# A change to a kernel

A Trainium2 kernel in raw Bass. Each change is traced through the code before it is run; then its result is given, and at the end why.

## The inputs

From the reference program:

~~~python
D_MODEL = 1024
BATCH = 1
SEQ = 256
DEPTH = 2
GRID_W = 64
CTX_LEN = 256
N_MIXERS = 2
N_HEADS = 16
HEAD_DIM = D_MODEL // N_HEADS
NA_KH = 8
NA_KW = 16
NA_QCB = NA_KW
NA_KCB = 2 * NA_KW
WA_KV_HEADS = 4
WA_GROUPS = N_HEADS // WA_KV_HEADS
WA_WINDOW = 128
WA_BLOCK = 128
D_FF = 2816
FFN_RES = 0.5
ROPE_BASE = 10000.0
N_MOD = 9
ALPHA = (2 * DEPTH) ** 0.25
BETA = (8 * DEPTH) ** -0.25
LN_EPS = 1e-5
NEG_INF = -1e30
N_NA_LAYERS = (DEPTH + 1) // 2
N_WA_LAYERS = DEPTH // 2
SGU_HEADS = 4
SGU_HEAD_DIM = 64
SGU_W = SGU_HEADS * SGU_HEAD_DIM
CHUNK = 128
FNET_GROUPS = 4
FNET_GROUP_DIM = 64
FNET_W = FNET_GROUPS * FNET_GROUP_DIM
MLA_HEADS = 4
QK_NOPE_DIM = 128
QK_ROPE_DIM = 64
QK_DIM = QK_NOPE_DIM + QK_ROPE_DIM
V_DIM = 128
Q_LORA = 256
KV_LORA = 128
MLA_W = MLA_HEADS * V_DIM
Q_BLOCK = 128
ROPE_THETA = 10000.0
OFF_U = 0
OFF_V = OFF_U + SGU_W
OFF_F = OFF_V + SGU_W
OFF_Q = OFF_F + FNET_W
OFF_KV = OFF_Q + Q_LORA
OFF_KR = OFF_KV + KV_LORA
N_EXPERTS = 16
EPS = 1e-6
def setup_inputs(seed=0):
    out = dict(first_inputs(seed))
    for name, value in second_inputs(seed + 1).items():
        if name != "x":
            out[name + "_2"] = value
    return out
def setup_inputs(seed=0):
    import zlib
    import numpy as np
    out = dict(_drawn_inputs(seed))
    spreads = {}
    factors = {'ctx': 3.528,
     'b_mod': 7.356,
     'na_rpb': 8.0,
     'wa_sinks': 8.0,
     'ctx_2': 3.392,
     'b_ada_2': 4.233,
     'sgu_norm_2': 8.0,
     'b_sgu_2': 8.0,
     'q_lora_norm_2': 8.0,
     'kv_lora_norm_2': 8.0,
     'q_norm_2': 8.0,
     'k_norm_2': 8.0}
    for name, (base, spread) in spreads.items():
        noise = np.random.default_rng([zlib.crc32(name.encode()), seed]).standard_normal(out[name].shape)
        drawn = base * np.exp(spread * noise) if base else spread * noise
        out[name] = __import__('jax').numpy.asarray(drawn.astype(out[name].dtype))
    for name, factor in factors.items():
        out[name] = (out[name] * factor).astype(out[name].dtype)
    return out
~~~

## The kernel

This version passes the check below. Parts that the changes do not touch are left out, as marked.

~~~python
from collections import deque
from contextlib import ExitStack, contextmanager
import numpy as np
import concourse.bass as bass
from concourse import mybir
F32 = mybir.dt.float32
F32R = mybir.dt.float32r
ALU = mybir.AluOpType
ACT = mybir.ActivationFunctionType
AXX = mybir.AxisListType.X
ds = bass.ds
P = 128
D = 1024
KD = D // P
S = 256
C = 256
T = S + C
LAT, CTX = slice(0, S), slice(S, T)
# ... lines 19 to 27 left out
HD = 64
# ... lines 29 to 34 left out
RING = 4
# ... lines 36 to 51 left out
UNIT = 1024
# ... lines 53 to 55 left out
N_EXP = 16
# ... lines 57 to 62 left out
    at, out = 0, {}
# ... lines 64 to 74 left out
        at, w = lay[name]
# ... lines 76 to 130 left out
class Counts:
    def __init__(self, sems, start=()):
        self.sems, self.n, self.var, self.last = sems, dict(start), {}, None
    def sem(self, key):
        return self.sems[key.split(":")[0]]
    def value(self, key, more=0):
        return self.n.get(key, 0) + self.var.get(key, 0) + more
    def next(self, key, k=1):
        self.n[key] = self.n.get(key, 0) + k
        return self.sem(key), self.value(key)
    def peek(self, key, more=0):
        return self.sem(key), self.value(key, more)
    def filled(self, b):
        return self.sems[f"bank_ready{b}"], self.value(f"bank_read{b}")
# ... lines 145 to 153 left out
        before = dict(self.n)
# ... lines 155 to 167 left out
SEMS = (
# ... lines 169 to 182 left out
       "slots_ready", "gate_used", "up_used", "silu_ready", "hid_ready", "hid_turned", "kv_ready", "rope_half", "mixed", "gate_root"]
    + [f"expert_full{r}" for r in range(len(RING_SLOTS[1]))]
    + [f"down_used{t}" for t in range(4)]
    + [f"st_done{g}" for g in range(2)]
    + [f"sums_done{c}" for c in range(T // P)]
    + [f"square_sum{c}" for c in range(T // P)]
    + ["consts_in", "consts_made", "root_made", "token_hi", "tokens_split", "place_ready", "place_turned", "oh_ready", "ohw_ready"]
)
def ffn_loops(riders):
    yield "up", 0, 0, 1, 1, None
    for half, (_, nf) in enumerate(HALVES):
        for kind, first, last, ridden in (("up", 1 - half, nf // 2, riders[2 * half]), ("down", 0, KD // 2, riders[2 * half + 1])):
# ... lines 195 to 201 left out
def build(nc, a, out):
    lay, _ = table_layout()
    base = (nc.sbuf_base + 31) // 32 * 32
    top = [base]
    def at(name, shape, dt, offset):
        return nc.alloc_sbuf_tensor_at(name, shape, dt, offset=offset)
# ... lines 208 to 215 left out
    whi = new("whi", [P, RING, UNIT], F32R)
    wlo = new("wlo", [P, RING, UNIT], F32R)
    xin_at = top[0]
    xhi = new("xhi", [P, KD, T], F32R)
    xlo = new("xlo", [P, KD, T], F32R)
    big = top[0]
# ... lines 222 to 229 left out
    small = new("small", [P, 64])
    eps_ln, eps_rms, eps_eps = small[:, 61:62], small[:, 62:63], small[:, 63:64]
    sinks, nsinks = small[:, 8:24], small[:, 24:40]
    KB = 1024
# ... lines 234 to 237 left out
    hlo = at("hlo", [P, 12, T], F32R, big + 24 * KB)
    hm = at("hm", [P, KD, T], F32, big + 48 * KB)
    mrow = at("mrow", [P, MOD_COLS // 4], F32, big + 48 * KB)
    acc = at("acc", [P, 2, MOD_COLS], F32, big + 52 * KB)
    first_row = at("first_row", [P, MOD_COLS // 4], F32, big + 34 * KB)
    ctx_in = at("ctx_in", [P, KD, T], F32, xin_at + 16 * KB)
    aohi = at("aohi", [P, KD, T], F32R, big)
    aolo = at("aolo", [P, KD, T], F32R, big + 16 * KB)
    qW = at("qW", [P, 4, S], F32, big + 32 * KB)
    kW = at("kW", [P, 2, T], F32, big + 36 * KB)
# ... lines 248 to 254 stand in the diff
    vN = at("vN", [P, 2, 4, P], F32, big + 40 * KB)
    vT = at("vT", [P, T], F32, big + 44 * KB)
    probN = at("probN", [P, 2, T], F32, big + 46 * KB)
    pTN = [at(f"pTN{g}", [P, 2, 4 - 2 * g, S], F32, big + o * KB) for g, o in enumerate((50, 58))]
# ... lines 259 to 261 left out
    vtok = at("vtok", [P, 4, 2 * P], F32, big + 8 * KB)
    fd = at("fd", [P, 4, 4 * P], F32, big + 12 * KB)
# ... lines 264 to 273 left out
    pT2 = at("pT2", [P, 2, 4, S], F32, big + 56 * KB)
    gathered = [at(f"gathered{l}", [P, KD, N_EXP, (2 - l) * CAP], F32, big) for l in range(DEPTH)]
    experts = [at(f"experts{r}", [P, EXPERT_UNIT], F32, o) for r, o in enumerate([ring_at + 16 * KB * r for r in range(5)] + [big + 48 * KB, big + 32 * KB, big + 16 * KB])]
# ... lines 277 to 280 left out
    small_at = top[0]
    mod_ring = at("mod_ring", [P, MOD_RING, MOD_COLS], F32, small_at)
# ... lines 283 to 288 stand in the diff
    wukv = new("wukv", [P, D])
    wsgu = new("wsgu", [P, 4, P])
    bsgu = new("bsgu", [P, 2, P])
    wr = new("wr", [P, KD, N_EXP])
    st = at("st", [P, N_EXP // 2, S], F32, small_at)
# ... lines 294 to 306 left out
    def tab(name, *cols):
        at0, w = lay[name]
        return tables[:, at0:at0 + w] if not cols else tables[:, at0 + cols[0]:at0 + cols[1]]
# ... lines 310 to 316 left out
    with ExitStack() as ctx:
        s = {name: ctx.enter_context(nc.semaphore(name)) for name in SEMS}
        bank = [ctx.enter_context(nc.psum_tensor(f"bank{b}", [P, T], F32)) for b in range(8)]
# ... lines 320 to 332 left out
        def mirrored(x):
            v = x.rearrange("p (r c) -> p r c", c=GRID_W)
            steps = [list(d) for d in v.ap]
# ... lines 336 to 349 stand in the diff
        WA_LOADS = [1, 1, 1, 2, 2] + [2 if WA_COMING[n_][0] == "q" else 1 for n_ in sorted(WA_COMING) if WA_COMING[n_][3] == KD]
        def two_heads(j):
            first = j // 4 * 8 + j % 4
            return first, first + 5 - 2 * (j % 2)
        def outputs(x, j):
            tile = j // 4 * 4 + j % 4 // 2
            return x[:, tile:tile + 3:2, LAT]
        def roped(kind, j):
            return kW[:, j, LAT] if kind == "k" else qW[:, j % 4, :]
# ... lines 359 to 380 left out
        def expert_used(l, u):
            p, (kind, i) = u // len(PAIR_UNITS), PAIR_UNITS[u % len(PAIR_UNITS)]
            done = l * N_EXP + 2 * p + i + 1
# ... lines 384 to 390 left out
        def _(sp):
            n = Counts(s)
            unit_no = [0]
            def unit(src, width):
                slot = unit_no[0] % RING
                unit_no[0] += 1
                sp.wait_ge(*n.next("split_ready"))
                kt, cols = src.shape[1], src.shape[2]
                dst = raw[:, slot, 0:kt * cols].rearrange("p (k c) -> p k c", k=kt)
                sp.dma_start(dst, src).then_inc(s[f"raw_full{slot}"], 16)
            def up_down(w_in, w_out, riders, after_three=None):
                wi = w_in.rearrange("(k p) n -> p k n", p=P)
                wo = w_out.rearrange("(k p) n -> p k n", p=P)
                for kind, half, start, times, reps, rider in ffn_loops(riders):
                    f0, nf = HALVES[half]
                    with n.loop(sp, times, dict(split_ready=4 * reps)) as i:
                        for u in range(4 * reps):
# ... lines 408 to 414 left out
                            else:
                                d, part = q // 2, q % 2
                                k0 = f0 + part * (nf // 2)
# ... lines 418 to 443 left out
            for l in range(DEPTH):
# ... lines 445 to 455 left out
                else:
# ... lines 457 to 470 left out
                    for step_no in sorted(WA_COMING):
                        kind, j, first, _ = WA_COMING[step_no]
# ... lines 473 to 512 left out
        def _(pe):
            n = Counts(s, {"split_ready:use": RING, "macs_done": MACS_AHEAD})
            use_no = [0]
            pe.sem_inc(s["units_done"], RING)
# ... lines 517 to 519 left out
            def acquire(b):
                pe.wait_ge(*n.next(f"bank_read{b}:free"))
            def evacuated(b):
                pe.wait_ge(*n.peek(f"bank_read{b}:free", 1))
            def passed():
                pe.sem_inc(s["pe_passed"], 1)
            def unit():
                slot = use_no[0] % RING
                use_no[0] += 1
                pe.wait_ge(*n.next("split_ready:use"))
                return slot
# ... lines 531 to 557 left out
            def product(b, slot, kt, k0, hi, lo, cols, first, last, x_wait=False, done="units_done", w0=0):
                for k in range(kt):
                    if x_wait:
                        pe.wait_ge(*n.next("x_ready"))
                    wh, wl = (w[:, slot, (w0 + k) * P:(w0 + k + 1) * P] for w in (whi, wlo))
                    o = bank[b][:, cols]
                    pe.matmul(o, wh, hi[:, k0 + k, cols], start=(first and k == 0), stop=False)
                    pe.matmul(o, wh, lo[:, k0 + k, cols], start=False, stop=False)
                    mm = pe.matmul(o, wl, hi[:, k0 + k, cols], start=False, stop=(last and k == kt - 1))
                if done:
                    mm.then_inc(s[done], 1)
# ... lines 569 to 636 left out
            def stop_by_halves(tiles, lat_banks, ctx_banks, hi, lo, turn=None):
                slots = []
                for parts, b in zip(tiles, lat_banks):
                    acquire(b)
                    for j, (k0, kt) in enumerate(parts):
                        slots.append(unit())
                        product(b, slots[-1], kt, k0, hi, lo, LAT, j == 0, j == len(parts) - 1,
                                done="half_made" if j == len(parts) - 1 else None)
# ... lines 645 to 660 left out
            def products_by_halves(banks, lat_only=None):
                before = input_tiles(2)
                slots = []
                def tile(b, slot, g, k, last, done):
                    wh, wl = (w[:, slot, k * P:(k + 1) * P] for w in (whi, wlo))
# ... lines 666 to 688 left out
            def up_down(cols, riders, new_cond=False, new_context=False, by_halves=False):
                before = None if by_halves else input_tiles()
                for kind, half, start, times, reps, rider in ffn_loops(riders):
# ... lines 692 to 702 left out
                    if kind == "down" and start == 0:
                        made = n.n.get("hidden_ready", 0)
# ... lines 705 to 755 left out
                    mm = pe.matmul(bank[4][:, c * P:(c + 1) * P], tab("ident")[0:32 * len(tiles), 32 * c:32 * c + 1].broadcast_to([32 * len(tiles), P]),
                                   tmp[0:32 * len(tiles), 0, 0:P], start=True, stop=True, skip_group_check=True)
# ... lines 758 to 773 left out
            slots, begun = {}, {}
            def output_tile(b, k, hi, lo, cols, start=False, stop=False):
                wh, wl = (w[:, begun[b], k * P:(k + 1) * P] for w in (whi, wlo))
# ... lines 777 to 787 left out
            def finish_output(b, ks, hi, lo, cols):
                for k in ks:
                    mm = output_tile(b, k, hi, lo, cols, stop=(k == ks[-1]))
                mm.then_inc(s["units_done"], 1)
                begun.pop(b)
            def neighbourhood():
                def scores(n_):
                    pair, g, tt, nk = step(n_)
                    if g + tt == 0:
                        evacuated(0)
                        evacuated(1)
                    acquire(3)
                    acquire(4)
                    for e in range(2):
                        rows = slice(e * HD, (e + 1) * HD)
                        t = 2 * g + tt
                        pe.matmul(bank[3 + e][:, 0:nk * P], qN[rows, pair % 2, t * P:(t + 1) * P], kN[rows, pair % 2, T - nk * P:T],
                                  start=True, stop=True, skip_group_check=True).then_inc(s["bank_ready4" if e else "score_ready"], 1)
# ... lines 806 to 811 left out
                def turn_probabilities(n_):
                    pair, g, tt, nk = step(n_)
                    for e in range(2):
# ... lines 815 to 818 left out
                        mm.then_inc(s[f"bank_ready{5 + e}"], 1)
# ... lines 820 to 834 left out
                for n_ in range(STEPS):
# ... lines 836 to 838 left out
                    for i in coming_products(n_):
# ... lines 840 to 843 left out
                        wh, wl = (w[:, slots[b], k * P:(k + 1) * P] for w in (whi, wlo))
# ... lines 845 to 847 left out
                        if k == KD - 1:
                            mm.then_inc(s["units_done"], 1)
# ... lines 850 to 857 left out
            def window():
                made = {}
                rope0 = n.n.get("q_ready", 0)
                n.next("q_ready", len(ROPED))
                def scores(n_):
                    j, tt = n_ // 2, n_ % 2
                    if tt == 0:
                        pe.wait_ge(s["q_ready"], rope0 + ROPED.index(("q", j)) + 1)
                    acquire(3)
                    acquire(4)
                    for e in range(2):
                        rows = slice(e * HD, (e + 1) * HD)
                        pe.matmul(bank[3 + e][:, :], qW[rows, j % 4, tt * P:(tt + 1) * P], kW[rows, j // 4, :],
                                  start=True, stop=True, skip_group_check=True).then_inc(s["bank_ready4" if e else "score_ready"], 1)
                def turn(b, kind, j):
                    acquire(b)
                    if kind == "v":
                        for t in range(4):
                            mm = pe.transpose(bank[b][:, t * P:(t + 1) * P], vF[:, t * P:(t + 1) * P], tab("ident"))
# ... lines 877 to 917 stand in the diff
                        evacuated(5)
                        evacuated(6)
                        if j % 2 == 0:
                            acquire(7)
                        for kt in range(4):
                            for e in range(2):
                                rows, to = slice(e * HD, (e + 1) * HD), (e + j) % 2 * HD
                                mm = pe.matmul(bank[7][to:to + HD, e * S:(e + 1) * S], vW[:, j // 4, kt, rows], pTW[:, e, kt, :],
                                               start=(kt == 0), stop=(kt == 3), skip_group_check=True)
# ... lines 927 to 935 stand in the diff
                    for b in range(3):
                        finish_output(b, (KD - 1,), aohi, aolo, cols)
                    for b in (3, 0, 1):
                        acquire(b)
                        product(b, unit(), KD, 0, aohi, aolo, cols, True, True)
# ... lines 941 to 953 left out
            for k in range(KD):
# ... lines 955 to 958 left out
                mm.then_inc(s[f"bank_ready{b}"], 1)
            pe.wait_ge(*n.next("cond_ready"))
            for l in range(DEPTH):
                ctx_too = l < DEPTH - 1
                cols = slice(0, T) if ctx_too else LAT
# ... lines 964 to 966 left out
                if l == 0:
                    products_by_halves(range(3))
# ... lines 969 to 976 stand in the diff
                    layer_norm(cols)
                up_down(cols, RIDERS[2 * l + 1], new_context=l > 0, by_halves=l == 0)
# ... lines 979 to 982 left out
            def small_product(b, pairs, o=slice(0, T), rows=slice(0, P), acq=True, ready=True):
# ... lines 984 to 987 left out
                if ready:
                    mm.then_inc(s[f"bank_ready{b}"], 1)
            for l in range(DEPTH):
# ... lines 991 to 1005 left out
                def spread(side, c):
                    pe.wait_ge(*n.next("inverse_ready"))
                    for hh in range(MLA_HEADS):
                        acquire(4 + hh)
                        if side == 0 and hh < 2:
                            pe.sem_inc(s[f"bank_ready{4 + hh}"], 1)
# ... lines 1012 to 1023 left out
                for i in range(2):
                    acquire(6 + i)
                    for k in range(2):
                        for e in range(2):
# ... lines 1028 to 1030 left out
                            if k == 1:
                                mm.then_inc(s[f"bank_ready{6 + i}" if e else "rope_half"], 1)
# ... lines 1033 to 1055 left out
                for tt in tts:
# ... lines 1057 to 1061 left out
                    mm.then_inc(s[f"bank_ready{b}"], 1)
# ... lines 1063 to 1069 left out
                for half in range(len(tts) // 2):
# ... lines 1071 to 1075 left out
                    mm.then_inc(s[f"bank_ready{6 + half}"], 1)
                into(9)
                steps = list(mla_steps(ctx_too))
                def scores(n_):
                    pair, g, tt, nk, _ = steps[n_]
                    q, keys = slice((2 * g + tt) * P, (2 * g + tt + 1) * P), slice(T - nk * P, T)
                    acquire(3)
                    acquire(4)
                    for e in range(2):
                        pe.matmul(bank[3 + e][:, 0:nk * P], qn[:, 2 * pair + e, q], kn[:, 2 * pair + e, keys], start=True, stop=False,
                                  skip_group_check=True)
                    for e in range(2):
                        rows = slice(e * HD, (e + 1) * HD)
                        pe.matmul(bank[3 + e][:, 0:nk * P], qr[rows, pair, q], kr[rows, pair, keys], start=False, stop=True,
                                  skip_group_check=True).then_inc(s["bank_ready4" if e else "score_ready"], 1)
# ... lines 1091 to 1151 left out
                for n_, (pair, g, tt, nk, last) in enumerate(steps):
# ... lines 1153 to 1164 left out
                    if n_ in MLA_BEGUN[l]:
                        items = MLA_BEGUN[l][n_]
# ... lines 1167 to 1261 left out
                def turn():
                    pe.wait_ge(*n.next("hid_ready", 2))
                    acquire(0)
                    for j in range(4):
                        mm = pe.transpose(bank[0][:, j * P:(j + 1) * P], hid[:, :].rearrange("p (a j) -> p j a", j=4)[:, j, :], tab("ident"))
                    mm.then_inc(s["hid_turned"], 1)
# ... lines 1268 to 1341 left out
        def _(act):
# ... lines 1343 to 1351 left out
            def split():
                if left[0] == 0:
                    return
                left[0] -= 1
                slot = split_no[0] % RING
                split_no[0] += 1
                act.wait_ge(*n.next(f"raw_full{slot}", 16 * (loads.popleft() if loads else 1)))
                act.wait_ge(*n.next("units_done:free"))
                act.activation(whi[:, slot, :], raw[:, slot, :], ACT.Copy).then_inc(*n.mark("hi_ready"))
            def units(k):
                for _ in range(k):
                    split()
                act.wait_ge(*n.next("units_done", k))
# ... lines 1365 to 1421 left out
            def half_root(g):
# ... lines 1423 to 1425 left out
                act.activation(tmp[rows, 0, 0:P], bank[5][rows, 0:P], ACT.Sqrt, bias=eps_ln[rows, :]).then_inc(*n.mark("bank_read5"))
# ... lines 1427 to 1472 left out
            def square_root(cols, eps):
# ... lines 1474 to 1476 left out
                act.activation(tmp[0:rows, 0, 0:P], bank[5][0:rows, 0:P], ACT.Sqrt, bias=eps[0:rows, :]).then_inc(*n.mark("bank_read5"))
# ... lines 1478 to 1485 left out
            def neighbourhood():
                def move(pair, b):
                    if b == 0:
                        act.activation(qN[:, pair % 2, :].rearrange("p (r c) -> p r c", c=GRID_W), mirrored(bank[0][:, :]), ACT.Copy,
                                       scale=HD ** -0.5).then_inc(*n.mark("bank_read0"))
                    elif b == 1:
                        n.next("bank_read1")
                    else:
                        act.activation(vT[:, :], bank[2][:, :], ACT.Copy).then_inc(*n.mark("bank_read2"))
                def exp(n_):
                    nk = step(n_)[3]
                    for e in range(2):
                        x = probN[:, e, 0:nk * P]
                        act.wait_ge(*n.next(f"bank_read{3 + e}"))
                        act.activation(x, x, ACT.Exp, bias=small[:, e:e + 1], scale=-1.0, accum_out=small[:, 2 + e:3 + e]).then_inc(*n.mark("exp_ready"))
# ... lines 1501 to 1505 left out
                for n_ in range(STEPS):
                    pair, g, tt, nk = step(n_)
                    for e in range(2):
                        act.wait_ge(*n.filled(5 + e))
# ... lines 1510 to 1516 left out
                    if n_ % 4 == 3:
                        act.wait_ge(*n.next("out_half"))
                        act.wait_ge(*n.filled(7))
# ... lines 1520 to 1522 left out
                        if n_ + 1 < STEPS:
                            n.next("bank_read5")
            def window():
                def move(kind, j, b):
                    if kind == "q":
                        act.activation(qW[:, j % 4, :], bank[b][:, LAT], ACT.Copy, scale=HD ** -0.5).then_inc(*n.mark(f"bank_read{b}"))
                    else:
                        x = kW[:, j, :] if kind == "k" else vF[:, :]
                        act.activation(x, bank[b][:, :], ACT.Copy).then_inc(*n.mark(f"bank_read{b}"))
# ... lines 1532 to 1560 stand in the diff
                        move(kind, t, "kvq".index(kind))
                    if n_ % 4 == 3:
                        act.wait_ge(*n.next("out_half"))
                        act.wait_ge(*n.filled(7))
# ... lines 1565 to 1571 stand in the diff
                        units(1)
                        n.next(f"bank_read{b}")
                    n.next("units_done", 2)
# ... lines 1575 to 1610 left out
            for l in range(DEPTH):
# ... lines 1612 to 1633 left out
                if l:
                    for b in (4, 5):
                        act.wait_ge(*n.peek(f"bank_read{b}"))
# ... lines 1637 to 1639 left out
                    for k in range(KD):
                        act.wait_ge(*n.next("scaled"))
                        act.activation(hm[:, k, LAT], h[:, k, LAT], ACT.Square, bias=v("ln_b", 5 * KD + k, 1)).then_inc(*n.mark("squared"))
# ... lines 1643 to 1645 left out
            def copy(b, dst, src):
                act.wait_ge(*n.filled(b))
                act.activation(dst, src, ACT.Copy).then_inc(*n.mark(f"bank_read{b}"))
            n.next("h_ready", 7)
            for l in range(DEPTH):
# ... lines 1651 to 1657 left out
                def into(idx, function=ACT.Copy, scale=1.0, squares=None):
# ... lines 1659 to 1663 left out
                    act.activation(kr_raw[:, c] if j == 9 else px[:, j, c], bank[b][:, c], function, scale=scale).then_inc(*n.mark(f"bank_read{b}"))
                def root(b, j, c, eps):
                    act.activation(tmp[:, j, c], bank[b][:, c], ACT.Sqrt, bias=eps).then_inc(*n.mark(f"bank_read{b}"))
# ... lines 1667 to 1670 left out
                act.wait_ge(*n.filled(4))
# ... lines 1672 to 1716 left out
                def exp(n_):
                    nk = steps[n_][3]
                    for e in range(2):
                        act.wait_ge(*n.next("max_ready"))
                        act.activation(prob2[:, e, 0:nk * P], bank[3 + e][:, 0:nk * P], ACT.Exp, bias=small[:, e:e + 1],
                                       accum_out=small[:, 2 + e:3 + e]).then_inc(*n.mark(f"bank_read{3 + e}"))
# ... lines 1723 to 1776 left out
                for k in range(KD):
# ... lines 1778 to 1781 left out
                    for g, b in enumerate(banks):
                        if k % 2:
                            act.activation(gathered[l][:, k, :, g * CAP:(g + 1) * CAP], bank[b][:, :].rearrange("p (e s) -> p e s", s=CAP), ACT.Identity,
                                           bias=gains[:, 2 + g, k:k + 1], scale=gains[:, g, k:k + 1]).then_inc(*n.mark(f"bank_read{b}"))
# ... lines 1786 to 1843 left out
        def _(dve):
# ... lines 1845 to 1852 left out
            def split():
                if left[0] == 0:
                    return
                left[0] -= 1
                slot = split_no[0] % RING
                split_no[0] += 1
                dve.wait_ge(*n.next("hi_ready"))
                dve.tensor_tensor(wlo[:, slot, :], raw[:, slot, :], whi[:, slot, :].bitcast(F32), ALU.subtract)\
                    .then_inc(*n.mark("split_ready"))
            def units(k):
                for _ in range(k):
                    split()
                dve.wait_ge(*n.next("units_done", k))
# ... lines 1866 to 2061 left out
            def reciprocal_root(cols, last_split=False):
                x = tmp[0:cols.stop // 4, 0, 0:P]
                dve.wait_ge(*n.next("bank_read5"))
# ... lines 2065 to 2068 left out
                dve.wait_ge(*n.filled(4))
            def norm_read():
                own()
                dve.sem_inc(*n.mark("bank_read4"))
            def modulated_bias(i, m, shift, scale):
                bias = v("ln_b", i, KD).unsqueeze(2).broadcast_to([P, KD, 2])
                own()
                dve.tensor_tensor(mb[:, :, :], bias, mod[:, MOD_IN[m], scale * KD:(scale + 1) * KD, :], ALU.mult).then_inc(*n.mark("dve"))
# ... lines 2077 to 2079 left out
            def layer_norm(cols, l, j, then=None):
                dve.wait_ge(*n.filled(4))
# ... lines 2082 to 2109 left out
            def neighbourhood():
                def move(pair, b):
                    if b == 1:
                        dve.tensor_copy(kN[:, pair % 2, :], bank[1][:, :]).then_inc(*n.mark("bank_read1"))
                    else:
                        n.next(f"bank_read{b}")
                def values(pair):
                    dve.wait_ge(*n.filled(5))
                    dve.tensor_copy(vN[:, pair % 2, :, :], bank[5][:, :].rearrange("p (t c) -> p t c", c=P)).then_inc(*n.mark("bank_read5"))
                def most(n_):
                    pair, g, tt, nk = step(n_)
                    for e in range(2):
                        dve.wait_ge(*(n.filled(4) if e else n.next("score_ready")))
                        if g + tt == 0:
                            dve.wait_ge(*n.next("bias_ready"))
                        own()
                        dve.tensor_tensor_reduce(probN[:, e, 0:nk * P], bank[3 + e][:, 0:nk * P], bt[pair % 2][:, e, tt, T - nk * P:T] if g == 0
                                                 else bt[pair % 2][:, e, tt, S:T], -1.0, 3.0e38, ALU.add, ALU.min, small[:, e:e + 1])\
                            .then_inc(*n.mark(f"bank_read{3 + e}"))
                def normalise(n_):
                    nk = step(n_)[3]
                    total = small[:, 2:4]
                    dve.wait_ge(*n.next("exp_ready", 2))
                    own()
                    dve.reciprocal(total, total).then_inc(*n.mark("dve"))
                    own()
                    for e in range(2):
                        x = probN[:, e, 0:nk * P]
                        dve.tensor_scalar(x, x, total[:, e:e + 1], None, ALU.mult).then_inc(*n.mark("p_ready"))
# ... lines 2139 to 2144 left out
                for n_ in range(STEPS):
                    pair = n_ // 4
                    for e in range(2):
                        dve.wait_ge(*n.filled(5 + e))
                        n.next(f"bank_read{5 + e}")
                    if n_ + 1 < STEPS:
                        most(n_ + 1)
                        normalise(n_ + 1)
                    for b in tiles_done(n_):
                        units(1)
                        move((n_ + 5) // 4 if n_ >= 3 else 1, b)
                    if n_ % 4 == 3:
                        dve.wait_ge(*n.next("ao_hi"))
                        dve.tensor_tensor(aolo[:, pair, :].rearrange("p (r c) -> p r c", c=GRID_W), mirrored(bank[7][:, :]),
                                          aohi[:, pair, :].bitcast(F32).rearrange("p (r c) -> p r c", c=GRID_W), ALU.subtract)\
                            .then_inc(*n.mark("bank_read7"))
                        if n_ + 1 < STEPS:
                            values(pair + 1)
            def rotate(b, x):
                dve.wait_ge(*n.filled(b))
                own()
                dve.tensor_tensor(tmp[:, 1, LAT], bank[b][:, LAT], tab("sin"), ALU.mult).then_inc(*n.mark(f"bank_read{b}"))
                own()
                dve.tensor_tensor(x, x, tab("cos"), ALU.mult).then_inc(*n.mark("dve"))
                own()
                dve.tensor_tensor(x, x, tmp[:, 1, LAT], ALU.add).then_inc(*n.mark("q_ready"))
            def window():
                def most(n_):
                    j, tt = n_ // 2, n_ % 2
                    if tt == 0:
                        own()
                        first, second = two_heads(j)
                        dve.tensor_copy(masked[:, :, T], nsinks[:, first:second + 1:second - first]).then_inc(*n.mark("dve"))
                    for e in range(2):
                        head = two_heads(j)[e]
                        dve.wait_ge(*(n.filled(4) if e else n.next("score_ready")))
# ... lines 2181 to 2194 stand in the diff
                        rotate(b, roped(kind, j))
                        return
# ... lines 2197 to 2219 stand in the diff
                    if n_ % 4 == 3:
                        dve.wait_ge(*n.next("ao_hi"))
# ... lines 2222 to 2228 stand in the diff
                if stop:
                    for k in range(KD - 2):
                        units(1)
# ... lines 2232 to 2247 left out
            dve.wait_ge(*n.filled(4))
            own()
            dve.tensor_copy(vec[:, :, :], bank[4][:, :].rearrange("p (j c) -> p j c", c=P)).then_inc(*n.mark("bank_read4"))
            own()
            dve.tensor_scalar(nsinks[:, :], sinks[:, :], -1.0, None, ALU.mult).then_inc(*n.mark("vec_ready"))
            for k in range(KD):
                b = 5 + k % 2
                dve.wait_ge(*n.filled(b))
# ... lines 2256 to 2304 left out
            def copy(b, dst, src, key=None):
                dve.wait_ge(*n.filled(b))
# ... lines 2307 to 2310 left out
            for l in range(DEPTH):
# ... lines 2312 to 2321 left out
                dve.wait_ge(*n.next("bank_read4"))
# ... lines 2323 to 2361 left out
                def most(n_):
                    nk = steps[n_][3]
                    for e in range(2):
                        dve.wait_ge(*(n.filled(4) if e else n.next("score_ready")))
                        own()
                        dve.tensor_reduce(small[:, e:e + 1], bank[3 + e][:, 0:nk * P], AXX, ALU.max, negate=True).then_inc(*n.mark("max_ready"))
                def normalise(n_):
                    nk = steps[n_][3]
                    total = small[:, 2:4]
                    for e in range(2):
                        dve.wait_ge(*n.next(f"bank_read{3 + e}"))
                    own()
                    dve.reciprocal(total, total).then_inc(*n.mark("dve"))
                    own()
                    for e in range(2):
                        x = prob2[:, e, 0:nk * P]
                        dve.tensor_scalar(x, x, total[:, e:e + 1], None, ALU.mult).then_inc(*n.mark("p_ready"))
# ... lines 2379 to 2438 left out
                dve.tensor_copy(tmp[0:32 * nt, 0, 0:P], bank[4][0:32 * nt, 0:P]).then_inc(*n.mark("bank_read4"))
# ... lines 2440 to 2475 left out
                dve.tensor_tensor(place, place, taken, ALU.mult).then_inc(*n.mark("place_ready"))
# ... lines 2477 to 2483 left out
                dve.sem_inc(*n.mark("bank_read2"))
# ... lines 2485 to 2645 left out
                    pool.tensor_tensor(tok_lo[x], tok_f[x], tok_hi[x].bitcast(F32), ALU.subtract).then_inc(s["tokens_split"], 1)
# ... lines 2647 to 2669 left out
~~~

## The check

Each version is built for the chip and then run in the instruction-level simulator with its race detector on. The run must end, and the outputs must be finite and agree with the reference within bounds. A version can fail by a data race, a semaphore race, a deadlock, NaN or inf, wrong values, a read of memory that it has not written, or a refusal by the build. The simulator fills memory that was never written with NaN and refuses most reads of bytes that still belong to an earlier tile.

## Change 1, to the kernel above

~~~diff
--- before.py
+++ after.py
@@ -248,7 +248,6 @@
     vF = at("vF", [P, T], F32, big + 40 * KB)
     vW = at("vW", [P, 2, 4, P], F32, big + 42 * KB)
     masked = at("masked", [P, 2, T + 8], F32, big + 46 * KB)
-    probW = at("probW", [P, 2, T + 8], F32, big + 51 * KB)
     pTW = at("pTW", [P, 2, 4, S], F32, big + 56 * KB)
     qN = at("qN", [P, 2, T], F32, big + 32 * KB)
     kN = at("kN", [P, 2, T], F32, big + 36 * KB)
@@ -283,6 +282,7 @@
     first_mod = [at(f"first_mod{i}", [P, KD // 2, MOD_COLS], F32, o) for i, o in enumerate(
         (xin_at, xin_at + 16 * KB, small_at, big + 18 * KB))]
     assert small_at + 16 * KB <= nc.sbuf_usable_end
+    probW = [at(f"probW{i}", [P, 2, T + 8], F32, o) for i, o in enumerate((big + 51 * KB, small_at))]
     bt = [at(f"bt{i}", [P, 2, 2, T], F32, small_at + 8 * KB * i) for i in range(2)]
     assert small_at + 16 * KB <= nc.sbuf_usable_end
     wuq = new("wuq", [P, 2, 768])
@@ -336,14 +336,14 @@
             steps[2][0] = -steps[2][0]
             return bass.AP(v.tensor, v.offset + GRID_W - 1, steps)
         WA_STEPS = 16
-        WA_COMING = {0: ("q", 2, 0, KD), 1: ("q", 3, 0, KD), 2: ("k", 1, 0, KD // 2), 3: ("k", 1, KD // 2, KD), 4: ("q", 4, 0, KD),
-                     5: ("q", 5, 0, KD), 6: ("v", 1, 0, KD // 2), 7: ("v", 1, KD // 2, KD), 9: ("q", 6, 0, KD), 10: ("q", 7, 0, KD)}
-        WA_TURNS = {1: ("q", 2), 2: ("q", 3), 4: ("k", 1), 5: ("q", 4), 6: ("q", 5), 8: ("v", 1), 10: ("q", 6), 11: ("q", 7)}
-        ROPED = [("k", 0), ("q", 0), ("q", 1)] + [x for _, x in sorted(WA_TURNS.items()) if x[0] != "v"]
+        WA_COMING = {-1: ("q", 2, 0, KD), 0: ("q", 3, 0, KD), 1: ("k", 1, 0, KD // 2), 2: ("k", 1, KD // 2, KD), 3: ("q", 4, 0, KD),
+                     4: ("q", 5, 0, KD), 6: ("v", 1, 0, KD // 2), 7: ("v", 1, KD // 2, KD), 8: ("q", 6, 0, KD), 9: ("q", 7, 0, KD)}
+        WA_TURNS = {0: (0, "q", 2), 2: (1, "q", 3), 3: (1, "k", 1), 4: (0, "q", 4), 5: (0, "q", 5), 8: (0, "v", 1), 9: (0, "q", 6), 10: (1, "q", 7)}
+        ROPED = [("k", 0), ("q", 0), ("q", 1)] + [x[1:] for _, x in sorted(WA_TURNS.items()) if x[1] != "v"]
         NA_BEGUN = {27: [(0, k) for k in range(5)], 28: [(0, 5)] + [(1, k) for k in range(3)], 29: [(1, k) for k in range(3, 6)] + [(0, 6)],
                     30: [(1, 6)] + [(2, k) for k in range(3)], 31: [(2, k) for k in range(3, 7)]}
-        WA_BEGUN = {11: [(0, k) for k in (0, 2, 1, 3)], 12: [(1, k) for k in (0, 2, 1, 3)], 13: [(2, k) for k in (0, 2, 1, 3)],
-                    14: [(0, 4), (0, 6), (1, 4), (1, 6)], 15: [(2, 4), (2, 6)]}
+        WA_BEGUN = {10: [(0, k) for k in (0, 2, 1, 3)], 11: [(1, k) for k in (0, 2, 1, 3)], 12: [(2, k) for k in (0, 2, 1, 3)],
+                    13: [(0, 4), (0, 6)], 14: [(1, 4), (1, 6)], 15: [(2, 4), (2, 6)]}
         MLA_BEGUN = ({3: [(0, 2), (0, 3)], 4: [(1, 2), (1, 3)], 5: [(0, 0), (0, 1)], 6: [(1, 0), (1, 1), (0, 4)], 7: [(0, 5), (1, 4), (1, 5)]},
                      {1: [(0, 2), (0, 3)], 2: [(1, 2), (1, 3), (0, 0), (0, 1)], 3: [(1, 0), (1, 1), (0, 4), (0, 5), (1, 4), (1, 5)]})
         MLA_SPLIT = ((3, 5), (1, 2))
@@ -877,41 +877,47 @@
                     else:
                         mm = pe.matmul(bank[b][:, LAT], tab("rot"), roped(kind, j), start=True, stop=True)
                     mm.then_inc(s[f"bank_ready{b}"], 1)
+                def coming(n_):
+                    kind, t, k0, k1 = WA_COMING[n_]
+                    b = "kvq".index(kind)
+                    c = LAT if kind == "q" else slice(0, T)
+                    if k0 == 0:
+                        acquire(b)
+                        slots[b] = unit()
+                    for k in range(k0, k1):
+                        wh, wl = (w[:, slots[b], k * P:(k + 1) * P] for w in (whi, wlo))
+                        pe.matmul(bank[b][:, c], wh, xhi[:, k, c], start=(k == 0), stop=False)
+                        pe.matmul(bank[b][:, c], wh, xlo[:, k, c], start=False, stop=False)
+                        mm = pe.matmul(bank[b][:, c], wl, xhi[:, k, c], start=False, stop=(k == KD - 1))
+                    if k1 == KD:
+                        mm.then_inc(s["units_done"], 1)
+                        made[kind, t] = n.peek(f"bank_read{b}:free", 1)
+                acquire(3)
+                q1 = unit()
+                product(3, q1, KD // 2, 0, xhi, xlo, LAT, True, False, done=None)
                 evacuated(0)
                 turn(4, "k", 0)
                 evacuated(2)
                 turn(5, "q", 0)
                 evacuated(1)
-                turn(6, "v", 0)
-                evacuated(3)
+                turn(7, "v", 0)
+                product(3, q1, KD // 2, KD // 2, xhi, xlo, LAT, False, True, w0=KD // 2)
                 scores(0)
-                turn(5, "q", 1)
+                turn(0, "q", 1)
+                coming(-1)
+                scores(1)
                 for n_ in range(WA_STEPS):
                     j = n_ // 2
                     for e in range(2):
                         pe.wait_ge(*n.next("p_ready"))
                         acquire(5 + e)
                         for kt in range(4):
-                            mm = pe.transpose(bank[5 + e][:, kt * P:(kt + 1) * P], probW[:, e, kt * P:(kt + 1) * P], tab("ident"))
+                            mm = pe.transpose(bank[5 + e][:, kt * P:(kt + 1) * P], probW[n_ % 2][:, e, kt * P:(kt + 1) * P], tab("ident"))
                         mm.then_inc(s[f"bank_ready{5 + e}"], 1)
-                    if n_ + 1 < WA_STEPS:
-                        scores(n_ + 1)
+                    if n_ + 2 < WA_STEPS:
+                        scores(n_ + 2)
                     if n_ in WA_COMING:
-                        kind, t, k0, k1 = WA_COMING[n_]
-                        b = "kvq".index(kind)
-                        c = LAT if kind == "q" else slice(0, T)
-                        if k0 == 0:
-                            acquire(b)
-                            slots[b] = unit()
-                        for k in range(k0, k1):
-                            wh, wl = (w[:, slots[b], k * P:(k + 1) * P] for w in (whi, wlo))
-                            pe.matmul(bank[b][:, c], wh, xhi[:, k, c], start=(k == 0), stop=False)
-                            pe.matmul(bank[b][:, c], wh, xlo[:, k, c], start=False, stop=False)
-                            mm = pe.matmul(bank[b][:, c], wl, xhi[:, k, c], start=False, stop=(k == KD - 1))
-                        if k1 == KD:
-                            mm.then_inc(s["units_done"], 1)
-                        if k1 == KD:
-                            made[kind, t] = n.peek(f"bank_read{b}:free", 1)
+                        coming(n_)
                     if n_ in WA_BEGUN:
                         begin_outputs(WA_BEGUN[n_], aohi, aolo, LAT)
                     if n_ % 2:
@@ -927,9 +933,9 @@
                                 if j % 2 and kt == 3:
                                     mm.then_inc(s["bank_ready7" if e else "out_half"], 1)
                     if n_ in WA_TURNS:
-                        kind, t = WA_TURNS[n_]
+                        b, kind, t = WA_TURNS[n_]
                         pe.wait_ge(*made[kind, t])
-                        turn(6 if kind == "v" else 5, kind, t)
+                        turn(b, kind, t)
             def out_projection(cols):
                 evacuated(7)
                 if cols.stop == T:
@@ -969,8 +975,6 @@
                     neighbourhood()
                 else:
                     products_by_halves(range(2), 2)
-                    acquire(3)
-                    product(3, unit(), KD, 0, xhi, xlo, LAT, True, True)
                     window()
                 out_projection(cols)
                 if l:
@@ -1532,29 +1536,35 @@
                 def exp(n_):
                     for e in range(2):
                         act.wait_ge(*n.next(f"bank_read{3 + e}"))
-                        act.activation(probW[:, e, 0:T + 1], masked[:, e, 0:T + 1], ACT.Exp, bias=small[:, e:e + 1], scale=-1.0,
+                        act.activation(probW[n_ % 2][:, e, 0:T + 1], masked[:, e, 0:T + 1], ACT.Exp, bias=small[:, e:e + 1], scale=-1.0,
                                        accum_out=small[:, 2 + e:3 + e]).then_inc(*n.mark("exp_ready"))
-                units(1)
+                split()
+                act.wait_ge(*n.next("units_done", 3))
                 move("k", 0, 0)
-                n.next("bank_read4")
-                units(1)
+                move("q", 0, 2)
                 move("v", 0, 1)
-                n.next("bank_read6")
-                units(1)
-                move("q", 0, 2)
-                n.next("bank_read5")
-                units(1)
+                for b in (4, 5, 7):
+                    n.next(f"bank_read{b}")
+                split()
+                split()
+                act.wait_ge(*n.next("units_done"))
                 move("q", 1, 3)
+                split()
                 exp(0)
-                n.next("bank_read5")
+                n.next("bank_read0")
+                act.wait_ge(*n.next("units_done"))
+                move("q", 2, 2)
+                exp(1)
                 for n_ in range(WA_STEPS):
                     j, tt = n_ // 2, n_ % 2
+                    if n_ == 1:
+                        split()
                     for e in range(2):
                         act.wait_ge(*n.filled(5 + e))
                         src = bank[5 + e][:, :].rearrange("p (k q) -> p k q", q=P)
                         act.activation(pTW[:, e, :, tt * P:(tt + 1) * P], src, ACT.Copy).then_inc(*n.mark(f"bank_read{5 + e}"))
-                    if n_ + 1 < WA_STEPS:
-                        exp(n_ + 1)
+                    if n_ + 2 < WA_STEPS:
+                        exp(n_ + 2)
                     if n_ in WA_COMING and WA_COMING[n_][3] == KD:
                         kind, t, _, _ = WA_COMING[n_]
                         units(1)
@@ -1565,7 +1575,7 @@
                         act.activation(outputs(aohi, j), bank[7][:, :].rearrange("p (e c) -> p e c", e=2), ACT.Copy).then_inc(*n.mark("ao_hi"))
                         n.next("bank_read7")
                     if n_ in WA_TURNS:
-                        n.next("bank_read6" if WA_TURNS[n_][0] == "v" else "bank_read5")
+                        n.next(f"bank_read{WA_TURNS[n_][0]}")
             def out_projection(by_halves):
                 if by_halves:
                     for b in (0, 1, 2, 3, 0, 1):
@@ -2181,14 +2191,14 @@
                         own()
                         dve.tensor_tensor_reduce(masked[:, e, 0:T], bank[3 + e][:, :], tab("wa_mask", tt * T, (tt + 1) * T), -1.0,
                                                  nsinks[:, head:head + 1], ALU.add, ALU.min, small[:, e:e + 1]).then_inc(*n.mark(f"bank_read{3 + e}"))
-                def normalise():
+                def normalise(n_):
                     total = small[:, 2:4]
                     dve.wait_ge(*n.next("exp_ready", 2))
                     own()
                     dve.reciprocal(total, total).then_inc(*n.mark("dve"))
                     own()
                     for e in range(2):
-                        x = probW[:, e, 0:T]
+                        x = probW[n_ % 2][:, e, 0:T]
                         dve.tensor_scalar(x, x, total[:, e:e + 1], None, ALU.mult).then_inc(*n.mark("p_ready"))
                 def turned(b, kind, j):
                     if kind != "v":
@@ -2197,23 +2207,31 @@
                     dve.wait_ge(*n.filled(b))
                     own()
                     dve.tensor_copy(vW[:, j, :, :], bank[b][:, :].rearrange("p (t c) -> p t c", c=P)).then_inc(*n.mark(f"bank_read{b}"))
-                units(4)
+                split()
                 for b in range(4):
                     n.next(f"bank_read{b}")
                 turned(4, "k", 0)
                 turned(5, "q", 0)
-                turned(6, "v", 0)
+                split()
                 most(0)
-                turned(5, "q", 1)
-                normalise()
+                split()
+                normalise(0)
+                n.next("units_done", 5)
+                n.next("bank_read2")
+                most(1)
+                turned(7, "v", 0)
+                turned(0, "q", 1)
+                split()
                 for n_ in range(WA_STEPS):
                     j, tt = n_ // 2, n_ % 2
                     for e in range(2):
-                        dve.wait_ge(*n.filled(5 + e))
                         n.next(f"bank_read{5 + e}")
                     if n_ + 1 < WA_STEPS:
-                        most(n_ + 1)
-                        normalise()
+                        normalise(n_ + 1)
+                    if n_ + 2 < WA_STEPS:
+                        most(n_ + 2)
+                    if n_ == 1:
+                        split()
                     if n_ in WA_COMING and WA_COMING[n_][3] == KD:
                         units(1)
                         n.next(f"bank_read{'kvq'.index(WA_COMING[n_][0])}")
@@ -2222,7 +2240,7 @@
                         dve.tensor_tensor(outputs(aolo, j), bank[7][:, :].rearrange("p (e c) -> p e c", e=2), outputs(aohi, j).bitcast(F32),
                                           ALU.subtract).then_inc(*n.mark("bank_read7"))
                     if n_ in WA_TURNS:
-                        turned(6 if WA_TURNS[n_][0] == "v" else 5, *WA_TURNS[n_])
+                        turned(*WA_TURNS[n_])
             def out_projection(cols, m, stop=None):
                 scale_residual(cols, m, 0)
                 dve.memset(hsum[:, cols], 0.0).then_inc(*n.mark("dve"))
~~~

### Trace

1. The hunks in order.
- probW becomes two buffers [P,2,520] F32 (4160 B): big+51 KB and small_at.
- WA_COMING gains step -1. WA_TURNS now carries a bank: q2 b0, q3 b1, k1 b1, q4 b0, q5 b0, v1 b0 at step 8, q6 b0, q7 b1. WA_BEGUN shifts.
- PE: `coming` is factored out, q1's product is split in bank 3, v0 turns in bank 7 and q1 in bank 0. Scores run two steps ahead, and probW is indexed by n_ % 2.
- PE, layer 1: the old acquire(3) and product are removed.
- ACT: new prologue, exp two ahead, bank_read counts follow the turn banks.
- DVE: new prologue, `normalise(n_)`, `most(n_ + 2)`, and the wait on filled(5+e) is gone.

2. Space. masked runs from big+46 KB to about 50.1 KB, probW[0] from 51 to 55.1 KB, and pTW starts at 56 KB. probW[1] fits in the asserted 16 KB at small_at, over bt[0], mod_ring and wuq. bt is used by layer 0's `neighbourhood`. The loads of wuq and the reuse of mod_ring are left out, so that overlap cannot be settled here.

3. Is probW[0] overwritten while PE reads it? exp(2) follows `act.wait_ge(*n.filled(5 + e))` for step 0 in ACT's loop. Those counts come from step 0's last transposes, which read probW[0]. The same holds for exp(n+2) at every n. Closed.

4. Is the single masked buffer safe, with small[:,0:4]? DVE runs `normalise(n_ + 1)`, which waits for both exp_ready of step n+1, before `most(n_ + 2)` writes masked and small[:,0:2]. exp(n+2) rewrites small[:,2:4] only after bank_read3 from most(n+2), whose `own()` stands behind the tensor_scalar reads. In the prologue normalise(0) precedes most(1). Closed.

5. Units. Prologue units are k0, v0, q0, q1, q2: five. ACT waits 3+1+1, and DVE counts `n.next("units_done", 5)`. Splits on each side are four in the prologue and one at n=1: five. WA_COMING still has eight entries with KD, in kind order q q k q q v q q, so WA_LOADS keeps its sequence. ACT's fourth split follows q1's move. The fifth, at n=1, follows q2's unit. No cycle appears.

6. q_ready order. ROPED is k0, q0, q1, q2, q3, k1, q4, q5, q6, q7. DVE rotates k0, q0, q1 in the prologue, then q2 at 0, q3 at 2, k1 at 3, q4 at 4, q5 at 5, q6 at 9, q7 at 10. scores(2) at n=0 needs q1; scores(4) at n=2 needs q2; scores(8) at n=6 needs q4, which implies k1; scores(12) at n=10 needs q6; scores(14) at n=12 needs q7. All precede. The qW slots j%4 are also free: q4 moves at 3, after scores(1); q7 moves at 9, after scores(7).

7. Bank reuse.
- Bank 0: q1, q2 (n=0), k1 product (n=1,2), q4 at 4, q5 at 5, v1 at 8, q6 at 9, output begun at 10.
- Bank 1: q3 at 2, k1 at 3, v1 product at 6 and 7, q7 at 10, output at 11.
- Each turn starts with `acquire(b)`. At n=2 bank 0 holds k1's finished product while q3 turns in bank 1.
- Bank 3: q1's two halves enclose work in other banks only, and scores(0)'s acquire(3) waits for q1's move.
Closed.

8. Who orders vW before the PV matmul? The matmul reads `vW[:, j // 4, kt, rows]`, and DVE writes it in `turned` with `tensor_copy(vW[:, j, :, :], ...)`, marking bank_read of the turn's bank. For v0 the bank is 7. At n=1, j=0, `if j % 2 == 0: acquire(7)` waits for that read. Closed for v0.

9. For v1 the turn is now `8: (0, "v", 1)`. The old turn went to bank 6, and PE's `evacuated(6)` (and acquire(6)) at n=9 covered the vW write. The new one marks bank_read0. The first reader is n=9, j=4, with vW[:,1]. PE's waits from the end of n=8 to that read are these:
- p_ready of step 9: normalise(9), which DVE runs at n=8 before the turn.
- acquire(5), acquire(6): ACT's reads of step 8.
- scores(11): acquire(3), acquire(4) need most(10), also DVE n=8 before the turn. tt=1, so no q_ready wait.
- coming(9), q7: acquire(2) needs ACT's move of q6 at n=8. `unit()` waits for a split.
- evacuated(5), evacuated(6): ACT's copies of step 9's transposes.
- acquire(7): the bank_read7 of DVE's n=7 subtraction, before the turn.
None is bank_read0. The next wait on bank 0 is q6's turn at n=9, issued after the PV matmuls.

10. Could an indirect path help? ACT in n=8 and n=9, up to the step 9 copies, waits on bank_read3/4 of most(10), a raw load, units_done, and filled(5), filled(6). None comes from DVE after the turn. exp(11), which needs most(11), is after the step 9 copies. Could q7's split be a late one? DVE's `units(1)` at step 9 splits and then waits for q7 itself, and the splits run up to RING = 4 units ahead. By step 5's count of five splits for five units the lead is kept, so q7's slot was split earlier than DVE's n=9. No path closes.

11. Correction to the breadth of step 10: DVE usually has time to finish its [128,512] PSUM copy while PE runs step 9's transposes, scores and 24 matmuls, so the values may well be right. That is timing, not an order. The Trainium skill's architecture page says that engines run in parallel and synchronize only through semaphores, so DVE's write and PE's read of vW[:,1] are unordered.

12. Remaining places. DVE's dropped filled(5+e) wait guarded only old probW reuse: normalise(n+1) now writes the other buffer, after exp(n+1), which ACT placed behind step n-1's transposes. pTW at n=2 is written after filled(5), filled(6), whose transposes follow PV of n=1 on PE; matmuls start and complete in program order per the Trainium skill's TensorE page. WA_BEGUN at 13 uses tiles 4 and 6, produced by j=4,5 at n=11. These close.

13. Weighing. The missing order on vW[:,1] holds on every schedule, since no wait of PE between v1's turn and step 9's PV names bank_read0 or anything DVE marks after v1's copy. The small_at overlap is open but unseen. The counts balance, so no hang is expected. The forecast is a data race at step 9 between DVE's vW write and PE's read.

Verdict before the run: it fails with a data race (chance of passing: 6 in 100).

### Result

The version deadlocked.

~~~text
DeadlockException: Deadlock detected!
simulate(): machine quiescent with 9 timeline(s) still parked — deadlock:
  Core 0: DVE waits for PE, PE waits for DVE.
  The program has branches, so an instruction said to be still to come may never run.
  Core 0: DVE is stuck at I-21800 (EventSemaphore, just before kernel.py:2176): bank_ready0 (Sem107) is 1 and must be >= 71. PE I-8895 (Matmult, kernel.py:878) would add 1, but comes 29 instructions after I-8864, where PE is stuck; 4 more instructions would add to it.
  Core 0: PE is stuck at I-8864 (EventSemaphore, just before kernel.py:870): q_ready (Sem176) is 2 and must be >= 3. DVE I-21805 (TensorTensor, kernel.py:2180) would add 1, but comes 3 instructions after I-21800, where DVE is stuck; 15 more instructions would add to it.
  Core 0: PL is stuck at I-25178 (DMACopy, kernel.py:2634): h_ready (Sem158) is 4 and must be >= 5. DVE I-22224 (EventSemaphore, just before kernel.py:2094) would add 1, but comes 246 instructions after I-21800, where DVE is stuck; 5 more instructions would add to it.
  Core 0: SP is stuck at I-1000 (DMACopy, kernel.py:464): split_ready (Sem105) is 270 and must be >= 271. DVE I-21807 (TensorTensor, kernel.py:1870) would add 1, but comes 4 instructions after I-21800, where DVE is stuck; 97 more instructions would add to it.
  Core 0: ACT is stuck at I-16616 (Activation, kernel.py:1539): bank_read3 (Sem118) is 74 and must be >= 75. DVE I-25683 (ISA, kernel.py:2192) would add 1, but comes 12 instruct
~~~

## Trying a fix

DVE stands in `turned(0, "q", 1)`: `rotate` waits with `n.filled(0)`, which asks `bank_ready0` for the total of `bank_read0`, 71. Products in banks 0 to 3 raise `bank_read` when read but signal `units_done`, so `bank_ready0` holds only this turn's 1. PE is in `scores(2)`, needing q1's rope as `q_ready` 3. The turn is finished; only its wait is wrong. The changed `WA_TURNS` repeats it for bank 1 and for v1's copy. A repair can count the turns signalled in low banks: `n.next(f"bank_ready{b}")`. The other PE adds listed, one plus four, are exactly the five remaining bank 0 turns. The message is cut in ACT's line. Step 9's missing order on `vW[:, 1]` lies behind this stop; PE needs `evacuated(0)` before its first reader, where v1's turn is still bank 0's last fill.

~~~diff
--- before.py
+++ after.py
@@ -922,4 +922,6 @@
                         begin_outputs(WA_BEGUN[n_], aohi, aolo, LAT)
                     if n_ % 2:
+                        if n_ == 9:
+                            evacuated(0)
                         evacuated(5)
                         evacuated(6)
@@ -2172,5 +2174,5 @@
                             values(pair + 1)
             def rotate(b, x):
-                dve.wait_ge(*n.filled(b))
+                dve.wait_ge(*(n.filled(b) if b > 3 else n.next(f"bank_ready{b}")))
                 own()
                 dve.tensor_tensor(tmp[:, 1, LAT], bank[b][:, LAT], tab("sin"), ALU.mult).then_inc(*n.mark(f"bank_read{b}"))
@@ -2205,5 +2207,5 @@
                         rotate(b, roped(kind, j))
                         return
-                    dve.wait_ge(*n.filled(b))
+                    dve.wait_ge(*(n.filled(b) if b > 3 else n.next(f"bank_ready{b}")))
                     own()
                     dve.tensor_copy(vW[:, j, :, :], bank[b][:, :].rearrange("p (t c) -> p t c", c=P)).then_inc(*n.mark(f"bank_read{b}"))
~~~

Six turns in bank 0 and three in bank 1 raise their `bank_ready` by one each, and DVE now waits for 1, 2 and so on. Each next turn stands behind `acquire(b)`, so no count runs ahead. At step 9 PE waits for v1's copy, which needs only step 8 work. Two risks remain: bank 1's semaphore likely, but not provably, starts at 0, and `probW[1]` at `small_at` may meet a left-out load of `wuq`. Chance of passing: 71 in 100.

The patched version passed the check.

The run confirms that the rotations finish and that no race or deadlock is left in the simulator; the patched version was not run on a chip. That bank 1's count starts at 0 was a guess at left-out lines, and the pass bears it out. The patch cures the fault and keeps the change. The `evacuated(0)` hunk was not tested alone. It could also stand after `evacuated(6)`. That no load of `wuq` meets `probW[1]` rests on left-out lines too; the simulator reported no such fault.

## Why change 1 failed

`filled(b)` pairs the semaphore `bank_ready` with a total of reads, so it works only where each counted read of a bank has a ready increment. That rule comes from the code, and the message confirms it. The earlier kernel turned in banks 4, 5 and 6, where the printed fills raise `bank_ready`.

The order on vW is separate: a reader on another engine needs a wait, direct or through a third engine, on something that the writer marks after its write. Bank 6's read count gave that for v1 before the change. A chip would hang on the first fault too: the Trainium skill's page on debugging hangs lists unsatisfiable semaphore waits as a cause.

The trace in hindsight. Step 7 went wrong. It closed the bank moves with "Each turn starts with `acquire(b)`", which tests only PE's right to write. No step read the consumer's `dve.wait_ge(*n.filled(b))` for b = 0 or 1, and step 6 assumed those rotations would run. The printed `filled`, beside `done="units_done"` in `product` and `mm.then_inc(s["units_done"], 1)` in `coming`, showed the mismatch: k0's move alone gives bank_read0 an increment that bank_ready0 lacks.

Step 13's "The counts balance" is false for the same reason, while step 5's counts of units and splits hold. Step 13 also ranked a fault at n=9 first, although DVE stops in its prologue and PE at n=0.

The missing order on vW[:,1] in steps 9 to 11 follows from the printed waits, but no run reached it without the added wait, so no run showed the race. The patched version does not have it, because of `evacuated(0)`.

To carry over. When a change moves work to another bank, check the consumer's wait as well as the producer's: if its threshold is taken from a read count, the semaphore it waits on must get one increment for each fill so counted, from the fill itself or from a separate increment.
